# Conformer block with half-step feed-forwards, causal convolution, mLSTM heads and layer norms

A Trainium2 kernel in Tile, and a series of changes to it. Each change is traced through the code, then its result is given.

The activations lie as sixteen feature tiles of 320 columns in SBUF, and the large matrix products multiply them by weight blocks that `Stream` loads in `wraw` chunks over the sync queue and splits into a high and a low `F32R` part. `mm3` issues three TensorE matmuls per block into a PSUM tile of tag `acc`, and ScalarE and VectorE read the finished tile out, mostly into tiles of tag `t`. Side work (normalisation tiles, gates, heads, convolutions) sits as generators in four lanes, and `gemm` steps the head of each lane once every four blocks. The program runs a feed-forward, the mixer, the output projection, a second feed-forward and `last_norm`, which stores `yT`. Tile derives all semaphores from the traced accesses and hands out the slots of each tag in the order of first writes.

## The inputs

The reference program's inputs, by name, type and shape:

~~~text
x_prompt: float32 [1, 256, 2048]
x_sample: float32 [8, 8, 2048]
state_C: float32 [1, 8, 4, 256, 512]
state_n: float32 [1, 8, 4, 256]
state_m: float32 [1, 8, 4]
cache_conv: float32 [1, 8, 30, 2048]
ffn1_w1: float32 [1, 2048, 5632]
ffn1_w3: float32 [1, 2048, 5632]
ffn1_w2: float32 [1, 5632, 2048]
ln1_g: float32 [1, 2048]
ln1_b: float32 [1, 2048]
w_in: float32 [1, 2048, 14344]
b_igate: float32 [1, 4]
b_fgate: float32 [1, 4]
mh_norm_g: float32 [1, 2048]
conv_w: float32 [1, 31, 2048]
conv_b: float32 [1, 2048]
conv_ln_g: float32 [1, 2048]
conv_ln_b: float32 [1, 2048]
w_out: float32 [1, 2048, 2048]
ln2_g: float32 [1, 2048]
ln2_b: float32 [1, 2048]
ffn2_w1: float32 [1, 2048, 5632]
ffn2_w3: float32 [1, 2048, 5632]
ffn2_w2: float32 [1, 5632, 2048]
ln3_g: float32 [1, 2048]
ln3_b: float32 [1, 2048]
~~~

## The kernel

This version passes the check below. Parts that the changes do not touch are left out, as marked.

~~~python
import collections
import functools
import numpy as np
import concourse.bass as bass
import concourse.tile as tile
from concourse import mybir
F32 = mybir.dt.float32
F32R = mybir.dt.float32r
AF = mybir.ActivationFunctionType
ALU = mybir.AluOpType
P = 128
D = 2048
KD = D // P
DFF = 5632
KF = DFF // P
SEQ = 256
NB = 8
NS = 8
TS = NB * NS
T = SEQ + TS
H = 4
DQK = 256
DV = 512
CW = 31
HIST = CW - 1
EPS = 1e-5
ALPHA = 2.0 ** 0.25
NQ = 4
QH = KF // NQ
CB = 8
PB = 4
SEGW = HIST + NS
TILES = (0, P, T - P)
Q0, K0, V0, O0, A0, G0, GA0, GB0 = 0, 8, 16, 32, 48, 64, 80, 96
GATE_COL = 2 * H * DQK + 2 * H * DV
def w_in_schedule():
    def qkv(h):
        return ([("q", 2 * h + j) for j in range(2)] + [("k", 2 * h + j) for j in range(2)]
                + [("v", 4 * h + j) for j in range(4)])
    def oga(h):
        return [x for j in range(4) for x in (("o", 4 * h + j), ("ga", 4 * h + j))]
    others = qkv(0) + qkv(1) + oga(0) + qkv(2) + oga(1) + qkv(3) + oga(2)
    groups = [[("a", 0), ("g", 0), ("a", 1), ("g", 1)]]
    steps = range(2, KD)
    done = 0
    for n, i in enumerate(steps):
        groups += [[("a", i)], [("g", i)]]
        upto = len(others) * (n + 1) // len(steps)
        groups += [[x] for x in others[done:upto]]
        done = upto
    tail = [("gb", j) for j in range(KD)] + oga(3)
    return groups + [[x] for x in tail]
W_IN_BASE = {"q": Q0, "k": K0, "v": V0, "o": O0, "a": A0, "g": G0, "ga": GA0, "gb": GB0}
def ffn_schedule():
    out = []
    for q in range(NQ):
        f0 = q * QH
        rest = list(range(f0, f0 + QH))
        if q == 0:
            out.append(("up", q, rest[:2]))
            rest = rest[2:]
        out += [("up", q, [f]) for f in rest]
        out += [("down", q, [m]) for m in range(KD)]
    return out
def w_out_schedule():
    return [[0, 1, 2, 3]] + [[m] for m in range(4, KD)]
def block_order():
    order = []
    def ffn(n):
        for kind, q, ms in ffn_schedule():
            if kind == "up":
                order.extend((f"ffn{n}_w{j}", k, m) for k in range(KD) for m in ms for j in (1, 3))
            else:
                order.extend((f"ffn{n}_w2", k, m) for m in ms for k in range(q * QH, (q + 1) * QH))
    ffn(1)
    for group in w_in_schedule():
        order.extend(("w_in", k, W_IN_BASE[x] + i) for k in range(KD) for x, i in group)
    for ms in w_out_schedule():
        order.extend(("w_out", k, m) for k in range(KD) for m in ms)
    ffn(2)
    return order
PARAMS = ["ln1_g", "ln1_b", "conv_b", "conv_ln_g", "conv_ln_b", "mh_norm_g", "ln2_g", "ln2_b", "ln3_g", "ln3_b"]
ROWS = 32 + H
R_M, R_K, R_E, R_W, R_N = 0, T, 2 * T, 3 * T, 1024
C_ID, C_TRI, C_BTRI, C_PICK, C_GATE, C_SEL = 0, 128, 256, 320, 352, 360
C_N = C_SEL + H * P
class Stream:
    AHEAD = 3
    RAW_AHEAD = 3
    def __init__(self, nc, pool, src, n_blocks):
        self.nc, self.pool, self.src = nc, pool, src
        self.n_chunks, self.n_parts = n_blocks // CB, n_blocks // PB
        self.raw, self.parts = {}, {}
        self.next_raw = self.next_split = 0
        self.i = 0
    def load(self, pieces=1):
        c = self.next_raw
        self.next_raw += 1
        t = self.pool.tile([P, CB * P], F32, tag="wraw", name="wraw", bufs=4)
        n = CB * P // pieces
        for i in range(pieces):
            s = slice(i * n, (i + 1) * n)
            self.nc.sync.dma_start(out=t[:, s], in_=self.src[c][:, s])
            yield
        self.raw[c] = t
    def _split(self, p):
        nc = self.nc
        c, j = divmod(p, CB // PB)
        raw = self.raw[c][:, j * PB * P:(j + 1) * PB * P]
        if (j + 1) * PB == CB:
            del self.raw[c]
        hi = self.pool.tile([P, PB * P], F32R, tag="whi", name="whi", bufs=5)
        lo = self.pool.tile([P, PB * P], F32R, tag="wlo", name="wlo", bufs=5)
        nc.scalar.activation(hi, raw, AF.Copy)
        nc.vector.tensor_tensor(out=lo, in0=raw, in1=hi.bitcast(F32), op=ALU.subtract)
        self.parts[p] = (hi, lo)
    def advance(self, p):
        while self.next_raw < min(p // (CB // PB) + self.RAW_AHEAD + 1, self.n_chunks):
            for _ in self.load():
                pass
        while self.next_split < min(p + self.AHEAD + 1, self.n_parts):
            self._split(self.next_split)
            self.next_split += 1
    def get(self):
        p, j = divmod(self.i, PB)
        if j == 0:
            self.parts.pop(p - 1, None)
            self.advance(p)
        self.i += 1
        hi, lo = self.parts[p]
        s = slice(j * P, (j + 1) * P)
        return hi[:, s], lo[:, s]
class Kernel:
    TICK = 4
    def __init__(self, tc, a):
        self.tc, self.nc, self.a = tc, tc.nc, a
        self.lanes = [collections.deque() for _ in range(4)]
        self.blocks = 0
    def later(self, gen, lane=0):
        self.lanes[lane].append(gen)
    def step(self, lane):
        if lane:
            try:
                next(lane[0])
            except StopIteration:
                lane.popleft()
    def tick(self):
        for lane in self.lanes:
            self.step(lane)
    def drain(self, lanes, done):
        while not done():
            assert any(self.lanes[i] for i in lanes)
            for i in lanes:
                self.step(self.lanes[i])
    def t(self, name, dtype=F32, shape=None):
        return self.tp.tile(shape or [P, T], dtype, tag="t", name=name)
    def acc(self, n=T):
        return self.ps.tile([P, n], F32, tag="acc", name="acc", bufs=5)
    def sm(self, shape, name):
        return self.ps.tile(shape, F32, tag="sm", name=name, bufs=3)
    def mm3(self, ps, block, xh, xl, first, last):
        hi, lo = block
        mm = self.nc.tensor.matmul
        mm(ps, hi, xh, start=first, stop=False)
        mm(ps, hi, xl, start=False, stop=False)
        mm(ps, lo, xh, start=False, stop=last)
    def gemm(self, accs, xs):
        n = len(xs)
        for k, (xh, xl) in enumerate(xs):
            for ps in accs:
                self.mm3(ps, self.stream.get(), xh, xl, k == 0, k == n - 1)
                self.blocks += 1
                if self.blocks % self.TICK == 0:
                    self.tick()
    def col(self, name, k):
        i = PARAMS.index(name) * KD + k
        return self.par[:, i:i + 1]
    def scol(self, name, factor, k):
        return self.scaled[name, factor][:, k:k + 1]
    def rsqrt(self, r, v):
        nc = self.nc
        t = self.t("rsq")
        nc.scalar.activation(t, v, AF.Ln)
        nc.scalar.activation(r, t, AF.Exp, scale=-0.5)
        nc.scalar.activation(t, r, AF.Square)
        nc.vector.tensor_tensor(out=t, in0=t, in1=v, op=ALU.mult)
        return nc.vector.scalar_tensor_tensor(out=r, in0=t, scalar=-3.0, in1=r, op0=ALU.add, op1=ALU.mult)
    def tanh_half(self, x, bias=None):
        t = self.t("th")
        self.nc.scalar.activation(t, x, AF.Tanh, scale=0.5, **({} if bias is None else {"bias": bias}))
        return t
    def sigmoid(self, x, bias=None):
        t = self.tanh_half(x, bias)
        self.nc.scalar.activation(t, t, AF.Copy, scale=0.5, bias=0.5)
        return t
    def preload_log(self):
        self.tc.keep_in_program_order(self.nc.scalar.preload_act_table_set("natural_log_exp_and_others"))
    def split(self, x, names=("xh", "xl")):
        nc = self.nc
        hi, lo = self.t(names[0], F32R), self.t(names[1], F32R)
        nc.scalar.activation(hi, x, AF.Copy)
        nc.vector.tensor_tensor(out=lo, in0=x, in1=hi.bitcast(F32), op=ALU.subtract)
        return hi, lo
    def total(self, ps, n, x, start=True, stop=True):
        for i, part in enumerate(self.split(x)):
            self.nc.tensor.matmul(ps, self.one_r[n], part, start=start and i == 0, stop=stop and i == 1)
    def ahead(self, j, z, name):
        nc = self.nc
        hi, lo = (self.t(x, F32R, [P, T + 2]) for x in ("eh", "el"))
        g = self.col(name + "_g", j)
        nc.scalar.activation(hi[:, :T], z, AF.Copy, scale=g)
        nc.vector.scalar_tensor_tensor(out=lo[:, :T], in0=z, scalar=g, in1=hi[:, :T].bitcast(F32), op0=ALU.mult, op1=ALU.subtract)
        for x, src in zip((hi, lo), self.gb[name]):
            nc.vector.tensor_copy(x[:, T:], src[:, j, :].bitcast(F32))
        return hi, lo
    def normed(self, ps, norm):
        nc = self.nc
        w = self.mp.tile([P, 2], F32, tag="w2", name="w2", bufs=4)
        nc.vector.tensor_copy(w, ps[:, T:])
        t = self.t("late")
        nc.vector.tensor_tensor(out=t, in0=ps[:, :T], in1=norm.r, op=ALU.mult)
        nc.vector.scalar_tensor_tensor(out=t, in0=norm.mr, scalar=w[:, 0:1], in1=t, op0=ALU.mult, op1=ALU.subtract)
        nc.scalar.activation(t, t, AF.Identity, scale=0.5, bias=w[:, 1:2])
        return t
    def first_group(self, count, norm, name):
        accs = [self.acc(T + 2) for _ in range(count)]
        ys = []
        def tiles():
            for k in range(KD):
                ys.append(self.affine_split(*norm.scaled(k, name)))
                norm.z[k] = None
                yield
        self.later(tiles(), 1)
        self.gemm(accs, norm.early)
        self.drain((1,), lambda: len(ys) == KD)
        norm.early.clear()
        return [self.normed(ps, norm) for ps in accs], ys
    def joined(self, x, name):
        t = self.t(name)
        hi, lo = x
        self.nc.gpsimd.tensor_tensor(out=t, in0=hi.bitcast(F32), in1=lo.bitcast(F32), op=ALU.add)
        return t
    def build(self):
        tc, nc, a = self.tc, self.nc, self.a
        with (
            tc.tile_pool(name="const", bufs=1) as cp,
            tc.tile_pool(name="w", bufs=2) as wp,
            tc.tile_pool(name="t", bufs=72) as tp,
            tc.tile_pool(name="m", bufs=2) as mp,
            tc.tile_pool(name="ps", bufs=2, space=bass.MemoryType.PSUM) as ps,
        ):
            self.tp, self.mp, self.ps = tp, mp, ps
            st = self.stream = Stream(nc, wp, a["wst"], len(block_order()))
            xs = []
            def x(n):
                k = len(xs)
                n = min(n, KD - k)
                raw = mp.tile([P, n * T], F32, tag="c0", name="xraw", bufs=3)
                nc.sync.dma_start(out=raw, in_=a["xT"][:, k * T:(k + n) * T])
                xs.extend(self.split(raw[:, i * T:(i + 1) * T]) for i in range(n))
            x(1)
            for _ in st.load(CB // PB):
                x(1)
            while len(xs) < KD:
                if st.next_raw <= st.RAW_AHEAD:
                    for _ in st.load():
                        pass
                x(2 if len(xs) < 7 else 3)
            self.consts(cp)
            norm = self.ffn(1, xs)
            mix, ys = self.mixer(norm)
            norm = self.out_proj(mix, ys)
            self.last_norm(self.ffn(2, None, norm))
    def consts(self, cp):
        nc, a = self.nc, self.a
        cst = cp.tile([P, C_SEL], F32, name="cst")
        nc.sync.dma_start(out=cst, in_=a["cst"][:, :C_SEL])
        sel = self.mp.tile([ROWS, H * P], F32, tag="c0", name="selraw", bufs=3)
        nc.sync.dma_start(out=sel, in_=a["cst"][:ROWS, C_SEL:])
        self.ident = cst[:, C_ID:C_ID + P]
        self.tri = cst[:, C_TRI:C_TRI + P]
        self.btri = cp.tile([P, P], F32, name="btri")
        nc.vector.memset(self.btri, 0.0)
        nc.sync.dma_start(out=self.btri[P - TS:, P - TS:], in_=a["cst"][:TS, C_BTRI:C_BTRI + TS])
        self.pick = cst[:, C_PICK:C_PICK + NB // 2 * NS]
        self.pick_g = cst[:4 * H, C_GATE:C_GATE + 2 * H]
        self.par = cp.tile([P, len(PARAMS) * KD], F32, name="par")
        nc.sync.dma_start(out=self.par, in_=a["par"])
        self.cw = cp.tile([P, KD, CW], F32, name="cw")
        nc.sync.dma_start(out=self.cw, in_=a["cw"])
        self.wg = cp.tile([P, KD, 2 * H], F32, name="wg")
        nc.sync.dma_start(out=self.wg, in_=a["wg"])
        self.gbias = cp.tile([P, 2 * H], F32, name="gbias")
        nc.sync.dma_start(out=self.gbias, in_=a["gbias"].partition_broadcast(P))
        self.n0 = cp.tile([P, H, 2, NB], F32, name="n0")
        nc.sync.dma_start(out=self.n0, in_=a["n0"])
        self.m0 = cp.tile([H, NB], F32, name="m0")
        nc.sync.dma_start(out=self.m0, in_=a["m0"])
        self.nn = cp.tile([P, H, 2, 1 + NB], F32, name="nn")
        self.ones = cp.tile([P, P], F32, name="ones")
        nc.vector.memset(self.ones, 1.0)
        self.mean_d = cp.tile([P, P], F32, name="mean_d")
        nc.vector.memset(self.mean_d, 1.0 / D)
        self.minus_mean = cp.tile([P, P], F32, name="minus_mean")
        nc.vector.memset(self.minus_mean, -1.0 / D)
        self.one_r = {}
        for n in (1, D, D // 2, DV):
            self.one_r[n] = cp.tile([P, P], F32R, name=f"one_{n}")
            nc.vector.tensor_scalar(self.one_r[n], self.ones, 1.0 / n, None, op0=ALU.mult)
        self.gb = {}
        for n in ("ln1", "ln2"):
            i = PARAMS.index(n + "_g")
            src = self.par[:, i * KD:(i + 2) * KD].rearrange("p (c k) -> p k c", c=2)
            hi, lo = (cp.tile([P, KD, 2], F32R, name=f"{n}_{x}") for x in ("hi", "lo"))
            nc.scalar.activation(hi, src, AF.Copy)
            nc.vector.tensor_tensor(out=lo, in0=src, in1=hi.bitcast(F32), op=ALU.subtract)
            self.gb[n] = hi, lo
        self.scaled = {}
        for f, names in (-0.5, [n for n in PARAMS if n.endswith("_g")]), (-0.125, ["mh_norm_g"]), (0.5, ["conv_ln_b"]):
            for n in names:
                if (n, f) not in self.scaled and not (n == "mh_norm_g" and f == -0.5):
                    t = cp.tile([P, KD], F32, name=f"{n}_scaled")
                    i = PARAMS.index(n) * KD
                    nc.vector.tensor_scalar(t, self.par[:, i:i + KD], f, None, op0=ALU.mult)
                    self.scaled[n, f] = t
        self.ident_r = cp.tile([P, P], F32R, name="ident_r")
        nc.vector.tensor_copy(self.ident_r, self.ident)
        self.sel = cp.tile([ROWS, H * P], F32R, name="sel")
        nc.vector.tensor_copy(self.sel, sel)
        self.kst = []
        for i in range(NB // 2):
            t = cp.tile([P, 2 * DQK], F32R, name=f"kst{i}")
            nc.vector.memset(t.bitcast(F32), 0.0)
            self.kst.append(t)
    def ffn(self, n, xs, norm=None):
        nc = self.nc
        z = [None] * KD
        hs = {}
        new = Norm(self, z, EPS / ALPHA ** 2, "ln1" if n == 1 else None, KD)
        for kind, q, ms in ffn_schedule():
            if kind == "up":
                if xs is None:
                    accs, xs = self.first_group(2 * len(ms), norm, "ln2")
                else:
                    accs = [self.acc() for _ in range(2 * len(ms))]
                    self.gemm(accs, xs)
                for j, f in enumerate(ms):
                    s = self.t("s")
                    nc.scalar.activation(s, accs[2 * j], AF.Silu)
                    hh = self.t("h")
                    nc.vector.tensor_tensor(out=hh, in0=s, in1=accs[2 * j + 1], op=ALU.mult)
                    hs[f] = self.split(hh, ("hh", "hl"))
                    if f == KF - 1:
                        self.preload_log()
                continue
            m, = ms
            if q == 0:
                z[m] = self.joined(xs[m], "z")
            ps = self.acc()
            self.gemm([ps], [hs[f] for f in range(q * QH, (q + 1) * QH)])
            nc.vector.scalar_tensor_tensor(out=z[m], in0=ps, scalar=0.5 / ALPHA, in1=z[m], op0=ALU.mult, op1=ALU.add)
            if q == NQ - 1:
                if m == 0:
                    xs.clear()
                new.add(m)
            if m == KD - 1:
                for f in range(q * QH, (q + 1) * QH):
                    del hs[f]
        new.finish()
        return new
    def last_norm(self, norm):
        nc = self.nc
        by_pe, by_pool = (0, 4, 8, 12), (3, 7, 11, 15)
        z, d = norm.z, {}
        def centre(k):
            eng = nc.gpsimd if k in by_pool else nc.vector
            eng.tensor_tensor(out=z[k], in0=z[k], in1=norm.mean, op=ALU.subtract)
            d[k] = z[k]
        with self.tc.issue_after(norm.sums.ins):
            for k in by_pe:
                d[k] = self.acc()
                nc.tensor.matmul(d[k], self.ident, z[k], start=True, stop=False)
                nc.tensor.matmul(d[k], self.minus_mean, norm.s, start=False, stop=True)
        for k in (3, 7, 1):
            centre(k)
        with self.tc.issue_after(norm.var.ins):
            for k in (2, 5, 6, 9, 11, 15):
                centre(k)
        first = None
        for k in list(d) + [k for k in range(KD) if k not in d]:
            with self.tc.issue_after((norm.last if k in d else first).ins):
                if k not in d:
                    centre(k)
                eng = nc.gpsimd if k in by_pool else nc.vector
                mul = eng.tensor_tensor(out=z[k], in0=d[k], in1=norm.r, op=ALU.mult)
                if eng is nc.vector and first is None:
                    first = mul
                g, b = self.scol("ln3_g", -0.5, k), self.col("ln3_b", k)
                if k % 3 == 1:
                    nc.vector.tensor_scalar(z[k], z[k], g, b, op0=ALU.mult, op1=ALU.add)
                else:
                    nc.scalar.activation(z[k], z[k], AF.Identity, scale=g, bias=b)
                nc.sync.dma_start(out=self.a["yT"][k], in_=z[k])
    def affine_split(self, u, b):
        nc = self.nc
        hi, lo = self.t("xh", F32R), self.t("xl", F32R)
        nc.scalar.activation(hi, u, AF.Identity, bias=b)
        nc.vector.scalar_tensor_tensor(out=lo, in0=u, scalar=b, in1=hi.bitcast(F32), op0=ALU.add, op1=ALU.subtract)
        return hi, lo
    def gates_product(self, ys):
        nc, mp = self.nc, self.mp
        w = mp.tile([P, KD, 2, 2 * H], F32R, tag="wgp", name="wgp", bufs=1)
        nc.scalar.activation(w[:, :, 0, :], self.wg, AF.Copy)
        nc.vector.tensor_tensor(out=w[:, :, 1, :], in0=self.wg, in1=w[:, :, 0, :].bitcast(F32), op=ALU.subtract)
        g8 = self.acc()[:4 * H, :]
        for k, parts in enumerate(ys):
            for i, x in enumerate(parts):
                nc.tensor.matmul(g8, w[:, k].rearrange("p i h -> p (i h)"), x, start=k + i == 0, stop=k == KD - 1 and i == 1)
        self.later(self.gates(g8))
    def gates(self, g8):
        nc, mp = self.nc, self.mp
        mm = nc.tensor.matmul
        row = lambda name: self.t(name)[:H, :]
        grow = self.t("grow")[:4 * H, :]
        nc.scalar.activation(grow, g8, AF.Copy)
        yield
        tp = self.sm([P, 3, 2 * H], "gt")
        for i, o in enumerate(TILES):
            mm(tp[:, i, :], grow[:, o:o + P], self.pick_g, start=True, stop=True)
        gt = mp.tile([P, 3, 2 * H], F32, tag="gt", name="gt", bufs=1)
# ... lines 431 to 433 left out
        sp = mp.tile([P, 3, H], F32, tag="sp", name="sp", bufs=1)
# ... lines 435 to 437 left out
        lf = mp.tile([P, 3, H], F32, tag="lf", name="lf", bufs=1)
# ... lines 439 to 446 left out
        b = mp.tile([P, 3, H], F32, tag="b", name="b", bufs=1)
        acol = mp.tile([P, 3, H], F32, tag="acol", name="acol", bufs=1)
# ... lines 449 to 476 left out
        rows = mp.tile([H, R_N], F32, tag="c0", name="rows", bufs=3)
        mrow, wk, em, wr = (rows[:, o:o + n] for o, n in ((R_M, T), (R_K, T), (R_E, T), (R_W, TS)))
        m0b = self.m0.unsqueeze(2).to_broadcast([H, NB, NS])
        nc.vector.tensor_scalar(mrow[:, :SEQ], cur[:, :SEQ], 0.0, None, op0=ALU.max)
        nc.vector.tensor_tensor(out=seg(mrow[:, SEQ:]), in0=seg(cur[:, SEQ:]), in1=m0b, op=ALU.max)
        nc.vector.tensor_scalar(wk[:, :SEQ], arow[:, :SEQ], mrow[:, SEQ - 1:SEQ], None, op0=ALU.subtract)
        last = seg(mrow[:, SEQ:])[:, :, NS - 1:].to_broadcast([H, NB, NS])
        nc.vector.tensor_tensor(out=seg(wk[:, SEQ:]), in0=seg(arow[:, SEQ:]), in1=last, op=ALU.subtract)
        nc.scalar.activation(wk, wk, AF.Exp)
        nc.vector.tensor_tensor(out=em, in0=brow, in1=mrow, op=ALU.add)
        mnew = mp.tile([H, 1 + NB], F32, tag="mnew", name="mnew", bufs=1)
        nc.vector.tensor_copy(mnew[:, 0:1], em[:, SEQ - 1:SEQ])
        nc.vector.tensor_copy(mnew[:, 1:], seg(em[:, SEQ:])[:, :, NS - 1])
        nc.scalar.activation(em, em, AF.Exp, scale=-1.0)
        nc.vector.tensor_tensor(out=seg(wr), in0=m0b, in1=seg(mrow[:, SEQ:]), op=ALU.subtract)
        nc.scalar.activation(wr, wr, AF.Exp)
        yield
        parts = mp.tile([ROWS, R_N], F32R, tag="parts", name="parts", bufs=1)
        nc.vector.memset(parts.bitcast(F32), 0.0)
        nc.scalar.activation(parts[:H], rows, AF.Copy)
        nc.vector.tensor_tensor(out=parts[32:32 + H], in0=rows, in1=parts[:H].bitcast(F32), op=ALU.subtract)
        self.acol, self.rows = acol, parts
        yield
        nc.sync.dma_start(out=self.a["m_new"], in_=mnew)
    def conv(self, i, acc_a, acc_g, done):
        nc, mp, a = self.nc, self.mp, self.a
        pu = mp.tile([P, HIST + SEQ], F32, tag="pu", name="pu", bufs=2)
        nc.gpsimd.memset(pu[:, :HIST], 0.0)
        us = mp.tile([P, NB, SEGW], F32, tag="us", name="us", bufs=2)
        nc.sync.dma_start(out=us[:, :, :HIST], in_=a["cache"][i])
        sg = self.sigmoid(acc_g)
        three = lambda x: x.rearrange("p (g e) -> p g e", e=NS)
        nc.vector.tensor_tensor(out=pu[:, HIST:], in0=sg[:, :SEQ], in1=acc_a[:, :SEQ], op=ALU.mult)
        nc.vector.tensor_tensor(out=us[:, :, HIST:], in0=three(sg[:, SEQ:]), in1=three(acc_a[:, SEQ:]), op=ALU.mult)
        y = self.t("cy")
        bias = self.col("conv_b", i)
        nc.scalar.activation(y[:, :SEQ], pu[:, :SEQ], AF.Identity, scale=self.cw[:, i, 0:1], bias=bias)
        yield
        yield
        yp = y[:, :SEQ]
        for w in range(1, CW):
            nc.vector.scalar_tensor_tensor(out=yp, in0=pu[:, w:w + SEQ], scalar=self.cw[:, i, w:w + 1], in1=yp, op0=ALU.mult, op1=ALU.add)
            yield
            if w == 3:
                nc.sync.dma_start(out=a["conv_p"][i], in_=pu[:, SEQ:])
                nc.sync.dma_start(out=a["conv_s"][i], in_=us[:, :, NS:])
            if w in (8, 16):
                self.conv_sample(i, us, y, (w // 8 - 1) * NB // 2)
                yield
        nc.scalar.activation(y[:, SEQ:], y[:, SEQ:], AF.Identity, bias=bias)
        done(y)
    def conv_sample(self, i, us, y, b0):
        nc, n = self.nc, NB // 2
        x = self.mp.tile([P, n, NS, CW], F32, tag="taps", name="taps", bufs=1)
        src = us[:, b0:b0 + n, :]
        (part, _), (step, _), _ = src.ap
        win = bass.AP(src.tensor, src.offset, [[part, P], [step, n], [1, NS], [1, CW]])
        taps = self.cw[:, i, :].unsqueeze(1).unsqueeze(1).to_broadcast([P, n, NS, CW])
        nc.vector.tensor_tensor(out=x, in0=win, in1=taps, op=ALU.mult)
        out = y[:, SEQ + b0 * NS:SEQ + (b0 + n) * NS].rearrange("p (g e) -> p g e", e=NS)
        nc.vector.tensor_reduce(out=out, in_=x, axis=mybir.AxisListType.X, op=ALU.add)
    def twofold(self, x, inner):
        nc = self.nc
        c = self.mp.tile([P, NB, 2, 2, NS], F32R, tag="cat", name="cat", bufs=3)
        hi, lo = (c[:, :, :, 0, :], c[:, :, :, 1, :]) if inner else (c[:, :, 0, :, :], c[:, :, 1, :, :])
        x4 = x.rearrange("p (g e) -> p g e", e=NS).unsqueeze(2).to_broadcast([P, NB, 2, NS])
        nc.scalar.activation(hi, x4, AF.Copy)
        nc.vector.tensor_tensor(out=lo, in0=x4, in1=hi.bitcast(F32), op=ALU.subtract)
        return c.rearrange("p b i j e -> p (b i j e)")
    def head(self, h, q, k, v):
# ... lines 547 to 550 left out
        def load(b):
            if b < NB:
                c0[b] = mp.tile([P, 2, DV], F32, tag="c0", name="c0", bufs=3)
                nc.sync.dma_start(out=c0[b], in_=a["C0"][b, h])
        rb = mp.tile([P, R_N], F32, tag="rb", name="rb", bufs=1)
# ... lines 556 to 563 left out
        dt = mp.tile([P, 448], F32, tag="dt", name="dt", bufs=1)
# ... lines 565 to 577 left out
        pt = mp.tile([P, 448], F32, tag="pt", name="pt", bufs=1)
        nc.vector.tensor_tensor(out=pt, in0=dt, in1=sp, op=ALU.mult)
        ph, pl = (mp.tile([P, 448], F32R, tag=x, name=x, bufs=1) for x in ("ph", "pl"))
# ... lines 581 to 588 left out
        for j in range(2):
            nn = self.nn[:, h, j, :]
            nc.vector.tensor_reduce(out=nn[:, 0:1], in_=kw[j][:, :SEQ], axis=mybir.AxisListType.X, op=ALU.add)
            ns = mp.tile([P, NB], F32, tag="ns", name="ns", bufs=2)
# ... lines 593 to 597 left out
        for i, o in enumerate(TILES):
# ... lines 599 to 601 left out
            x = [mp.tile([P, DV], F32R, tag=f"v{p}{i}", name="vt", bufs=1) for p in "hl"]
# ... lines 603 to 610 left out
        kt = [mp.tile([P, 2 * DQK], F32R, tag=f"k{p}", name="kt", bufs=1) for p in "hl"]
# ... lines 612 to 622 left out
        for j in range(2):
            x = mp.tile([P, TS], F32, tag="qs", name="qs", bufs=2)
# ... lines 625 to 629 left out
        for j in range(2):
            x = mp.tile([P, NB, NS], F32, tag="qn0", name="qn0", bufs=2)
# ... lines 632 to 642 left out
        cn = mp.tile([P, 2, DV], F32, tag="c0", name="cn", bufs=3)
# ... lines 644 to 661 left out
        vst = [mp.tile([P, DV], F32R, tag=f"vst{g}", name=f"vst{g}", bufs=1) for g in range(2)]
# ... lines 663 to 674 left out
        st = mp.tile([P, 2, DV], F32, tag="st", name="st", bufs=1)
        def halves(b):
            out = []
            for j in range(2):
                hi = mp.tile([P, DV], F32R, tag="chi", name="chi", bufs=2)
                lo = mp.tile([P, DV], F32R, tag="clo", name="clo", bufs=2)
                nc.scalar.activation(hi, c0[b][:, j, :], AF.Copy)
                nc.vector.tensor_tensor(out=lo, in0=c0[b][:, j, :], in1=hi.bitcast(F32), op=ALU.subtract)
                out.append((hi, lo))
            return out
# ... lines 685 to 708 left out
        for i in range(4):
# ... lines 710 to 723 left out
            yield
        def mean(xs):
            s = self.t("s")
            nc.vector.tensor_tensor(out=s, in0=xs[0], in1=xs[1], op=ALU.add)
            for x in xs[2:]:
                nc.vector.tensor_tensor(out=s, in0=s, in1=x, op=ALU.add)
            return s
# ... lines 731 to 752 left out
    def mixer(self, before):
# ... lines 754 to 756 left out
        norm = Norm(self, cy, EPS)
        parts, pend, so = {}, {}, {}
        mix = [None] * KD
        gated = set()
        ys = None
        def mixed(i):
            if i in so and i in gated:
                x = so.pop(i)
                nc.vector.scalar_tensor_tensor(out=x, in0=cy[i], scalar=0.5, in1=x, op0=ALU.mult, op1=ALU.add)
                cy[i] = None
                mix[i] = self.split(x, ("mh", "ml"))
        def conv_done(i, y):
            cy[i] = y
            norm.add(i)
            if norm.n == KD:
                norm.finish()
                self.later(conv_out(), 1)
        def conv_out():
            for j in range(KD):
                u, b = norm.scaled(j, "conv_ln")
                s = self.sigmoid(u, self.scol("conv_ln_b", 0.5, j))
                nc.vector.scalar_tensor_tensor(out=u, in0=u, scalar=b, in1=s, op0=ALU.add, op1=ALU.mult)
                self.silu_done = j + 1
                yield
        self.silu_done = 0
        for n, group in enumerate(w_in_schedule()):
            if ys is None:
                accs, ys = self.first_group(len(group), before, "ln1")
            else:
                accs = [self.acc() for _ in group]
                self.gemm(accs, ys)
            for (x, i), ps in zip(group, accs):
                if x in "qkv":
                    t = self.t(x)
                    nc.scalar.activation(t, ps, AF.Copy, scale=DQK ** -0.5 if x == "k" else 1.0)
                    h = i // (4 if x == "v" else 2)
                    parts.setdefault((x, h), []).append(t)
                    if x == "v" and i % 4 == 3:
                        self.later(self.head(h, *(parts.pop((y, h)) for y in "qkv")))
                elif x == "a":
                    pend[i] = ps
                elif x == "g":
                    self.later(self.conv(i, pend.pop(i), ps, functools.partial(conv_done, i)), 2 + i % 2)
                    self.step(self.lanes[2 + i % 2])
                elif x == "gb":
                    s = self.tanh_half(ps)
# ... lines 803 to 806 left out
                elif x == "o":
# ... lines 808 to 810 left out
                    hx = hv[i % 4]
                    nc.vector.scalar_tensor_tensor(out=hx, in0=hx, scalar=self.scol("mh_norm_g", -0.125, i), in1=rs, op0=ALU.mult, op1=ALU.mult)
                    nc.vector.scalar_tensor_tensor(out=hx, in0=s, scalar=1.0, in1=hx, op0=ALU.add, op1=ALU.mult)
                else:
                    s = self.tanh_half(ps)
                    hv, _ = self.heads[i // 4]
                    so[i], hv[i % 4] = hv[i % 4], None
                    nc.vector.scalar_tensor_tensor(out=so[i], in0=s, scalar=1.0, in1=so[i], op0=ALU.add, op1=ALU.mult)
                    mixed(i)
            if n == 2:
                self.gates_product(ys)
        return mix, ys
    def out_proj(self, mix, ys):
        nc = self.nc
        nc.sync.dma_start(out=self.a["n_new"], in_=self.nn)
        self.preload_log()
        z = [None] * KD
        norm = Norm(self, z, EPS / ALPHA ** 2, "ln2", 12)
        for m in range(KD):
            z[m] = self.joined(ys[m], "z")
            ys[m] = None
        for ms in w_out_schedule():
            accs = [self.acc() for _ in ms]
            self.gemm(accs, mix)
            for m, ps in zip(ms, accs):
                nc.vector.scalar_tensor_tensor(out=z[m], in0=ps, scalar=1.0 / ALPHA, in1=z[m], op0=ALU.mult, op1=ALU.add)
                norm.add(m)
        mix.clear()
        norm.finish()
        return norm
class Norm:
    HALF = KD // 2
    def __init__(self, k, z, eps, name=None, room=0):
        self.k, self.z, self.nc, self.eps = k, z, k.nc, eps
        self.name, self.room, self.own = name, room, room > 0
        self.s = self.q = self.c = None
        self.early = []
        self.late = False
        self.n, self.done, self.seen = 0, [], set()
    def _add(self, x, y):
        self.nc.vector.tensor_tensor(out=x, in0=x, in1=y, op=ALU.add)
    def _shift(self, j):
        self.nc.vector.tensor_tensor(out=self.z[j], in0=self.z[j], in1=self.c, op=ALU.subtract)
    def _square(self, z):
        t = self.k.t("sq")
        self.nc.scalar.activation(t, z, AF.Square)
        if self.q is None:
            self.q = t
        else:
            self._add(self.q, t)
    def _ahead(self, upto):
        while self.name and len(self.early) < upto:
            j = len(self.early)
            self.early.append(self.k.ahead(j, self.z[j], self.name))
# ... lines 865 to 888 left out
    def add(self, m):
        k, z = self.k, self.z
        if self.n == KD - 1:
            k.drain((1,), lambda: self.late)
        self.n += 1
        self.seen.add(m)
        if self.n <= self.HALF:
            if self.n == 1:
                self.s = k.t("ns")
                k.nc.vector.tensor_copy(self.s, z[m])
            else:
                self._add(self.s, z[m])
            self.done.append(m)
            if self.n == self.HALF:
                k.later(self.center(), 1)
        elif self.c is None:
            self.done.append(m)
        else:
            if not self.own:
                self._shift(m)
            self._add(self.s, z[m])
            self._square(z[m])
            if self.late:
                self._ahead(min(self.n, self.room))
# ... lines 913 to 930 left out
    def scaled(self, j, name):
        nc, k, z = self.nc, self.k, self.z[j]
        nc.vector.tensor_tensor(out=z, in0=z, in1=self.mean, op=ALU.subtract)
        nc.vector.scalar_tensor_tensor(out=z, in0=z, scalar=k.scol(name + "_g", -0.5, j), in1=self.r, op0=ALU.mult, op1=ALU.mult)
        return z, k.col(name + "_b", j)
# ... lines 936 to 975 left out
_OUTS = {
# ... lines 977 to 980 left out
def kernel(**inputs):
# ... lines 982 to 985 left out
    for name, x in _layout(inputs).items():
        arrays[f"in_{name}"] = x
        aps[name] = nc.dram_tensor(f"in_{name}", x.shape, mybir.dt.from_np(x.dtype), kind="ExternalInput").ap()
    for name, shape in _OUTS.items():
        aps[name] = nc.dram_tensor(f"out_{name}", shape, F32, kind="ExternalOutput").ap()
# ... lines 991 to 1011 left out
~~~

## The check

Each version is built for the chip and then run in the instruction-level simulator with its race detector on. The run must end, and the outputs must be finite and agree with the reference within bounds. A version can fail by a data race (a PSUM bank conflict among them), a semaphore race, a deadlock, NaN or inf, wrong values, a read of memory that it has not written, or a refusal by the build. The simulator fills memory that was never written with NaN and refuses most reads of bytes that still belong to an earlier tile. Tile gives a tile its slot at its first write; tiles of one tag take their slots in the order in which the code first writes them, while other ready work may be reordered; a deadlock over slots is found when the kernel is built.

## Change 1, to the kernel above

~~~diff
--- before.py
+++ after.py
@@ -40,8 +40,8 @@
     def oga(h):
         return [x for j in range(4) for x in (("o", 4 * h + j), ("ga", 4 * h + j))]
     others = qkv(0) + qkv(1) + oga(0) + qkv(2) + oga(1) + qkv(3) + oga(2)
-    groups = [[("a", 0), ("g", 0), ("a", 1), ("g", 1)]]
-    steps = range(2, KD)
+    groups = [[("a", 0), ("g", 0), ("a", 1), ("g", 1)], [("a", 2), ("g", 2)]]
+    steps = range(3, KD)
     done = 0
     for n, i in enumerate(steps):
         groups += [[("a", i)], [("g", i)]]
@@ -132,6 +132,7 @@
         return hi[:, s], lo[:, s]
 class Kernel:
     TICK = 4
+    WARM = 13
     def __init__(self, tc, a):
         self.tc, self.nc, self.a = tc, tc.nc, a
         self.lanes = [collections.deque() for _ in range(4)]
@@ -164,9 +165,12 @@
         mm(ps, hi, xh, start=first, stop=False)
         mm(ps, hi, xl, start=False, stop=False)
         mm(ps, lo, xh, start=False, stop=last)
-    def gemm(self, accs, xs):
+    def gemm(self, accs, xs, clear=False):
         n = len(xs)
-        for k, (xh, xl) in enumerate(xs):
+        for k in range(n):
+            xh, xl = xs[k]
+            if clear:
+                xs[k] = None
             for ps in accs:
                 self.mm3(ps, self.stream.get(), xh, xl, k == 0, k == n - 1)
                 self.blocks += 1
@@ -222,19 +226,28 @@
         nc.vector.scalar_tensor_tensor(out=t, in0=norm.mr, scalar=w[:, 0:1], in1=t, op0=ALU.mult, op1=ALU.subtract)
         nc.scalar.activation(t, t, AF.Identity, scale=0.5, bias=w[:, 1:2])
         return t
-    def first_group(self, count, norm, name):
-        accs = [self.acc(T + 2) for _ in range(count)]
+    def first_groups(self, norm, name):
         ys = []
         def tiles():
+            yield
+            yield
             for k in range(KD):
                 ys.append(self.affine_split(*norm.scaled(k, name)))
                 norm.z[k] = None
                 yield
+                if k % 3 == 2:
+                    yield
+        accs = [self.acc(T + 2) for _ in range(4)]
         self.later(tiles(), 1)
         self.gemm(accs, norm.early)
+        yield [self.normed(ps, norm) for ps in accs]
+        del accs
+        accs = [self.acc(T + 2), self.sm([P, T + 2], "acc")]
+        self.gemm(accs, norm.early, True)
         self.drain((1,), lambda: len(ys) == KD)
         norm.early.clear()
-        return [self.normed(ps, norm) for ps in accs], ys
+        yield [self.normed(ps, norm) for ps in accs]
+        yield ys
     def joined(self, x, name):
         t = self.t(name)
         hi, lo = x
@@ -258,6 +271,7 @@
                 raw = mp.tile([P, n * T], F32, tag="c0", name="xraw", bufs=3)
                 nc.sync.dma_start(out=raw, in_=a["xT"][:, k * T:(k + n) * T])
                 xs.extend(self.split(raw[:, i * T:(i + 1) * T]) for i in range(n))
+            self.warm_up()
             x(1)
             for _ in st.load(CB // PB):
                 x(1)
@@ -266,11 +280,16 @@
                     for _ in st.load():
                         pass
                 x(2 if len(xs) < 7 else 3)
-            self.consts(cp)
-            norm = self.ffn(1, xs)
+            norm = self.ffn(1, xs, cp=cp)
             mix, ys = self.mixer(norm)
             norm = self.out_proj(mix, ys)
             self.last_norm(self.ffn(2, None, norm))
+    def warm_up(self):
+        x = self.t("zero", F32R)
+        self.nc.vector.memset(x.bitcast(F32), 0.0)
+        ps = self.sm([P, T], "zero")
+        for i in range(self.WARM):
+            self.nc.tensor.matmul(ps, x[:, :P], x, start=i == 0, stop=i == self.WARM - 1)
     def consts(self, cp):
         nc, a = self.nc, self.a
         cst = cp.tile([P, C_SEL], F32, name="cst")
@@ -332,15 +351,20 @@
             t = cp.tile([P, 2 * DQK], F32R, name=f"kst{i}")
             nc.vector.memset(t.bitcast(F32), 0.0)
             self.kst.append(t)
-    def ffn(self, n, xs, norm=None):
+    def ffn(self, n, xs, norm=None, cp=None):
         nc = self.nc
         z = [None] * KD
         hs = {}
         new = Norm(self, z, EPS / ALPHA ** 2, "ln1" if n == 1 else None, KD)
-        for kind, q, ms in ffn_schedule():
+        first = None if xs else self.first_groups(norm, "ln2")
+        for i, (kind, q, ms) in enumerate(ffn_schedule()):
+            if i == 3 and cp:
+                self.consts(cp)
             if kind == "up":
-                if xs is None:
-                    accs, xs = self.first_group(2 * len(ms), norm, "ln2")
+                if first and i < 2:
+                    accs = next(first)
+                    if i == 1:
+                        xs = next(first)
                 else:
                     accs = [self.acc() for _ in range(2 * len(ms))]
                     self.gemm(accs, xs)
@@ -779,9 +803,12 @@
                 self.silu_done = j + 1
                 yield
         self.silu_done = 0
+        first = self.first_groups(before, "ln1")
         for n, group in enumerate(w_in_schedule()):
-            if ys is None:
-                accs, ys = self.first_group(len(group), before, "ln1")
+            if n < 2:
+                accs = next(first)
+                if n == 1:
+                    ys = next(first)
             else:
                 accs = [self.acc() for _ in group]
                 self.gemm(accs, ys)
@@ -817,7 +844,7 @@
                     so[i], hv[i % 4] = hv[i % 4], None
                     nc.vector.scalar_tensor_tensor(out=so[i], in0=s, scalar=1.0, in1=so[i], op0=ALU.add, op1=ALU.mult)
                     mixed(i)
-            if n == 2:
+            if n == 1:
                 self.gates_product(ys)
         return mix, ys
     def out_proj(self, mix, ys):
~~~

The change splits the first projection after `ln1` and after `ln2` into two passes over `norm.early`, adds warm-up matmuls, regroups the `w_in` schedule and moves `consts` into the first `ffn`. Two things are to be checked: whether the 72 slots of tag `t` suffice while `early`, `z`, `ys` and the `late` tiles overlap, and whether every tile made in `consts` is written before its first read.

`gemm` ticks once per four blocks, so the pass over sixteen `early` pairs with four accumulators makes 16 ticks. Two leading yields and one after every third tile let `tiles()` make at most eleven pairs in them. Tag `t` then holds 32 tiles of `early`, 22 of `ys`, 5 of `z`, and `norm.mean`, `norm.r` and `norm.mr`: 62. Four `late` tiles make 66. In the mixer two `th` and two `cy` make 70; in the second `ffn`, four `hh`/`hl` tiles replace the `late` tiles while `s` and `h` pass through. During the second pass a tick ends the use of four `early` tiles, and a `tiles()` step needs one slot net. The 72 slots suffice.

`ffn_schedule` starts with three "up" entries, [0, 1], [2] and [3], traced before `if i == 3 and cp:`. They use `xs`, `Stream`, `acc` and `t` tiles, and the lanes are empty. `warm_up` reads its own memset tile. The first reader outside `consts` is `Norm`, fed at `q == NQ - 1`. Inside, the `par` load precedes `gb` and `scaled`.

Verdict: it passes the check.

Result: the version passed the check.

## Change 2, on top of change 1

~~~diff
--- before.py
+++ after.py
@@ -269,7 +269,7 @@
                 k = len(xs)
                 n = min(n, KD - k)
                 raw = mp.tile([P, n * T], F32, tag="c0", name="xraw", bufs=3)
-                nc.sync.dma_start(out=raw, in_=a["xT"][:, k * T:(k + n) * T])
+                self.last_x = nc.sync.dma_start(out=raw, in_=a["xT"][:, k * T:(k + n) * T]).ins
                 xs.extend(self.split(raw[:, i * T:(i + 1) * T]) for i in range(n))
             self.warm_up()
             x(1)
@@ -359,7 +359,8 @@
         first = None if xs else self.first_groups(norm, "ln2")
         for i, (kind, q, ms) in enumerate(ffn_schedule()):
             if i == 3 and cp:
-                self.consts(cp)
+                with self.tc.issue_after(self.last_x):
+                    self.consts(cp)
             if kind == "up":
                 if first and i < 2:
                     accs = next(first)
@@ -394,37 +395,27 @@
         return new
     def last_norm(self, norm):
         nc = self.nc
-        by_pe, by_pool = (0, 4, 8, 12), (3, 7, 11, 15)
+        by_pe = (0, 1, 2, 4, 6, 8, 10, 12, 14)
+        by_dve = [k for k in range(KD) if k not in by_pe]
         z, d = norm.z, {}
         def centre(k):
-            eng = nc.gpsimd if k in by_pool else nc.vector
-            eng.tensor_tensor(out=z[k], in0=z[k], in1=norm.mean, op=ALU.subtract)
             d[k] = z[k]
-        with self.tc.issue_after(norm.sums.ins):
-            for k in by_pe:
+            return nc.vector.tensor_tensor(out=z[k], in0=z[k], in1=norm.mean, op=ALU.subtract)
+        with self.tc.issue_after(norm.var.ins):
+            for k in by_dve[:3]:
+                centre(k)
+        prev = norm.last
+        for k in range(KD):
+            if k in by_pe:
                 d[k] = self.acc()
                 nc.tensor.matmul(d[k], self.ident, z[k], start=True, stop=False)
                 nc.tensor.matmul(d[k], self.minus_mean, norm.s, start=False, stop=True)
-        for k in (3, 7, 1):
-            centre(k)
-        with self.tc.issue_after(norm.var.ins):
-            for k in (2, 5, 6, 9, 11, 15):
-                centre(k)
-        first = None
-        for k in list(d) + [k for k in range(KD) if k not in d]:
-            with self.tc.issue_after((norm.last if k in d else first).ins):
+            with self.tc.issue_after(prev.ins):
                 if k not in d:
                     centre(k)
-                eng = nc.gpsimd if k in by_pool else nc.vector
-                mul = eng.tensor_tensor(out=z[k], in0=d[k], in1=norm.r, op=ALU.mult)
-                if eng is nc.vector and first is None:
-                    first = mul
-                g, b = self.scol("ln3_g", -0.5, k), self.col("ln3_b", k)
-                if k % 3 == 1:
-                    nc.vector.tensor_scalar(z[k], z[k], g, b, op0=ALU.mult, op1=ALU.add)
-                else:
-                    nc.scalar.activation(z[k], z[k], AF.Identity, scale=g, bias=b)
-                nc.sync.dma_start(out=self.a["yT"][k], in_=z[k])
+                prev = nc.vector.tensor_tensor(out=z[k], in0=d[k], in1=norm.r, op=ALU.mult)
+            nc.scalar.activation(z[k], z[k], AF.Identity, scale=self.scol("ln3_g", -0.5, k), bias=self.col("ln3_b", k))
+            nc.sync.dma_start(out=self.a["yT"][k], in_=z[k])
     def affine_split(self, u, b):
         nc = self.nc
         hi, lo = self.t("xh", F32R), self.t("xl", F32R)
@@ -527,7 +518,8 @@
         pu = mp.tile([P, HIST + SEQ], F32, tag="pu", name="pu", bufs=2)
         nc.gpsimd.memset(pu[:, :HIST], 0.0)
         us = mp.tile([P, NB, SEGW], F32, tag="us", name="us", bufs=2)
-        nc.sync.dma_start(out=us[:, :, :HIST], in_=a["cache"][i])
+        with self.tc.issue_after(self.last_x):
+            nc.sync.dma_start(out=us[:, :, :HIST], in_=a["cache"][i])
         sg = self.sigmoid(acc_g)
         three = lambda x: x.rearrange("p (g e) -> p g e", e=NS)
         nc.vector.tensor_tensor(out=pu[:, HIST:], in0=sg[:, :SEQ], in1=acc_a[:, :SEQ], op=ALU.mult)
~~~

The change places the constant and `cache` loads behind the last `xT` load and rewrites `last_norm` so that nine tiles are centred on TensorE and all are scaled on VectorE in order. Two things are to be checked: whether nine `acc` tiles can pass through five slots under the `prev` chain, and whether the edges to `last_x` agree with the slot order of tag `c0`.

Each `d[k] = self.acc()` is written by two matmuls and read once, by the multiply `in0=d[k], in1=norm.r` that the same trip traces. The tiles come at `k` = 0, 1, 2, 4, 6, 8, 10, 12 and 14, so the sixth, at 8, takes the slot that the multiply of trip 0 releases. `issue_after(prev.ins)` puts each multiply behind that of the trip before, the first behind `norm.last`; otherwise a multiply waits for its own matmuls or its own `centre`. Every wait, for a slot or by an edge, points to something traced earlier, so five slots turn over. `z[k]` is overwritten only after its matmul has read it.

The `xT` loads carry 1, 1, 1, 2, 2, 3, 3 and 3 tiles: eight `xraw` tiles in three `c0` slots. `self.last_x` ends as the eighth load, which waits for the splits of the fifth. `selraw` is the ninth `c0` tile and waits for those of the sixth. These splits are traced before `consts` and read nothing from it. The edges from the `consts` and `cache` loads run in the same direction.

Verdict: it passes the check.

Result: the version passed the check.

## Change 3, on top of change 2

~~~diff
--- before.py
+++ after.py
@@ -269,7 +269,7 @@
                 k = len(xs)
                 n = min(n, KD - k)
                 raw = mp.tile([P, n * T], F32, tag="c0", name="xraw", bufs=3)
-                self.last_x = nc.sync.dma_start(out=raw, in_=a["xT"][:, k * T:(k + n) * T]).ins
+                nc.sync.dma_start(out=raw, in_=a["xT"][:, k * T:(k + n) * T])
                 xs.extend(self.split(raw[:, i * T:(i + 1) * T]) for i in range(n))
             self.warm_up()
             x(1)
@@ -280,7 +280,8 @@
                     for _ in st.load():
                         pass
                 x(2 if len(xs) < 7 else 3)
-            norm = self.ffn(1, xs, cp=cp)
+            self.consts(cp)
+            norm = self.ffn(1, xs)
             mix, ys = self.mixer(norm)
             norm = self.out_proj(mix, ys)
             self.last_norm(self.ffn(2, None, norm))
@@ -359,8 +360,7 @@
         first = None if xs else self.first_groups(norm, "ln2")
         for i, (kind, q, ms) in enumerate(ffn_schedule()):
             if i == 3 and cp:
-                with self.tc.issue_after(self.last_x):
-                    self.consts(cp)
+                self.consts(cp)
             if kind == "up":
                 if first and i < 2:
                     accs = next(first)
@@ -518,8 +518,7 @@
         pu = mp.tile([P, HIST + SEQ], F32, tag="pu", name="pu", bufs=2)
         nc.gpsimd.memset(pu[:, :HIST], 0.0)
         us = mp.tile([P, NB, SEGW], F32, tag="us", name="us", bufs=2)
-        with self.tc.issue_after(self.last_x):
-            nc.sync.dma_start(out=us[:, :, :HIST], in_=a["cache"][i])
+        nc.sync.dma_start(out=us[:, :, :HIST], in_=a["cache"][i])
         sg = self.sigmoid(acc_g)
         three = lambda x: x.rearrange("p (g e) -> p g e", e=NS)
         nc.vector.tensor_tensor(out=pu[:, HIST:], in0=sg[:, :SEQ], in1=acc_a[:, :SEQ], op=ALU.mult)
~~~

The change calls `consts` before the first `ffn` instead of inside it, and drops the edges that held its loads and the `cache` load behind the last `xT` load. Two things are to be checked: whether `selraw` can take its `c0` slot after the `xraw` tiles without a circular wait, and whether each `us` load still follows all accesses to its slot's earlier tile.

The calls of `x` load 1, 1, 1, 2, 2, 3, 3 and 3 tiles, so eight `xraw` tiles pass through three `c0` slots before `selraw`, the ninth. It takes the slot of the sixth, whose accessors are its load and the `split` calls in `x`. Those need slots of tag `t`, and 32 `xs` tiles with `zero` make 33 of 72. The weight loads in between fill the four `wraw` slots with chunks 0 to 3 and wait for nothing. The slot is released without any instruction of `consts` or `ffn`, and `ffn(1, xs)` leaves `cp` as None, so `consts` runs once.

`us` has two slots. `conv` of index `i` enters lane `2 + i % 2`, and `step` runs only the head of a lane, so two are open at most. The accessors of a `us` tile are its `cache` load, the product into `us[:, :, HIST:]`, two `conv_sample` products and the `conv_s` store, all traced before the next `conv` in that lane starts. Tile's release depends on all of them. The removed edge named only an `xT` load.

Verdict: it passes the check.

Result: the version passed the check.

## Change 4, on top of change 2

~~~diff
--- before.py
+++ after.py
@@ -87,8 +87,8 @@
 class Stream:
     AHEAD = 3
     RAW_AHEAD = 3
-    def __init__(self, nc, pool, src, n_blocks):
-        self.nc, self.pool, self.src = nc, pool, src
+    def __init__(self, nc, pool, src, n_blocks, pace):
+        self.nc, self.pool, self.src, self.pace = nc, pool, src, pace
         self.n_chunks, self.n_parts = n_blocks // CB, n_blocks // PB
         self.raw, self.parts = {}, {}
         self.next_raw = self.next_split = 0
@@ -111,8 +111,9 @@
             del self.raw[c]
         hi = self.pool.tile([P, PB * P], F32R, tag="whi", name="whi", bufs=5)
         lo = self.pool.tile([P, PB * P], F32R, tag="wlo", name="wlo", bufs=5)
-        nc.scalar.activation(hi, raw, AF.Copy)
-        nc.vector.tensor_tensor(out=lo, in0=raw, in1=hi.bitcast(F32), op=ALU.subtract)
+        self.pace.split(
+            nc.scalar.activation(hi, raw, AF.Copy),
+            nc.vector.tensor_tensor(out=lo, in0=raw, in1=hi.bitcast(F32), op=ALU.subtract))
         self.parts[p] = (hi, lo)
     def advance(self, p):
         while self.next_raw < min(p // (CB // PB) + self.RAW_AHEAD + 1, self.n_chunks):
@@ -130,13 +131,45 @@
         hi, lo = self.parts[p]
         s = slice(j * P, (j + 1) * P)
         return hi[:, s], lo[:, s]
+class Pace:
+    def __init__(self, tc):
+        self.tc, self.nc = tc, tc.nc
+        self.seen = 0
+        self.after = {}
+        self.parts = set()
+        self.us = 0.0
+    def look(self):
+        traced = self.nc.cur_bb.bb.instructions
+        for i in traced[self.seen:]:
+            if i.engine in self.after and i.name not in self.parts:
+                info = mybir.DependencyInfo(mybir.DependencyClass.NoSync, mybir.DependencyReason.DATA)
+                self.tc.add_manual_dep(i, self.after[i.engine].name, info, reason="behind the weights")
+                if i.engine == mybir.EngineType.DVE:
+                    n = 1
+                    for _, x in (i.ins if "Reduce" in type(i).__name__ else i.outs)[0].ap[1:]:
+                        n *= x
+                    self.us += (0.14 + n * 0.00107) * (4.0 if "Reciprocal" in type(i).__name__ else 1.0)
+        self.seen = len(traced)
+    def split(self, *made):
+        for x in made:
+            self.parts.add(x.ins.name)
+        self.look()
+        for x in made:
+            self.after[x.ins.engine] = x.ins
+    def spent(self):
+        self.look()
+        us, self.us = self.us, 0.0
+        return us
 class Kernel:
     TICK = 4
-    WARM = 13
+    ROOM = 1.1
+    LANES = (1, 0, 2, 3)
     def __init__(self, tc, a):
         self.tc, self.nc, self.a = tc, tc.nc, a
         self.lanes = [collections.deque() for _ in range(4)]
         self.blocks = 0
+        self.pace = Pace(tc)
+        self.debt = 0.0
     def later(self, gen, lane=0):
         self.lanes[lane].append(gen)
     def step(self, lane):
@@ -146,8 +179,12 @@
             except StopIteration:
                 lane.popleft()
     def tick(self):
-        for lane in self.lanes:
-            self.step(lane)
+        self.debt = max(self.debt + self.pace.spent() - self.ROOM, -self.ROOM)
+        for _ in range(2):
+            for i in self.LANES:
+                if self.debt < 0.0 and self.lanes[i]:
+                    self.step(self.lanes[i])
+                    self.debt += self.pace.spent() + 0.05
     def drain(self, lanes, done):
         while not done():
             assert any(self.lanes[i] for i in lanes)
@@ -263,15 +300,14 @@
             tc.tile_pool(name="ps", bufs=2, space=bass.MemoryType.PSUM) as ps,
         ):
             self.tp, self.mp, self.ps = tp, mp, ps
-            st = self.stream = Stream(nc, wp, a["wst"], len(block_order()))
+            st = self.stream = Stream(nc, wp, a["wst"], len(block_order()), self.pace)
             xs = []
             def x(n):
                 k = len(xs)
                 n = min(n, KD - k)
                 raw = mp.tile([P, n * T], F32, tag="c0", name="xraw", bufs=3)
-                self.last_x = nc.sync.dma_start(out=raw, in_=a["xT"][:, k * T:(k + n) * T]).ins
+                nc.sync.dma_start(out=raw, in_=a["xT"][:, k * T:(k + n) * T])
                 xs.extend(self.split(raw[:, i * T:(i + 1) * T]) for i in range(n))
-            self.warm_up()
             x(1)
             for _ in st.load(CB // PB):
                 x(1)
@@ -280,16 +316,11 @@
                     for _ in st.load():
                         pass
                 x(2 if len(xs) < 7 else 3)
-            norm = self.ffn(1, xs, cp=cp)
+            self.consts(cp)
+            norm = self.ffn(1, xs)
             mix, ys = self.mixer(norm)
             norm = self.out_proj(mix, ys)
             self.last_norm(self.ffn(2, None, norm))
-    def warm_up(self):
-        x = self.t("zero", F32R)
-        self.nc.vector.memset(x.bitcast(F32), 0.0)
-        ps = self.sm([P, T], "zero")
-        for i in range(self.WARM):
-            self.nc.tensor.matmul(ps, x[:, :P], x, start=i == 0, stop=i == self.WARM - 1)
     def consts(self, cp):
         nc, a = self.nc, self.a
         cst = cp.tile([P, C_SEL], F32, name="cst")
@@ -351,16 +382,13 @@
             t = cp.tile([P, 2 * DQK], F32R, name=f"kst{i}")
             nc.vector.memset(t.bitcast(F32), 0.0)
             self.kst.append(t)
-    def ffn(self, n, xs, norm=None, cp=None):
+    def ffn(self, n, xs, norm=None):
         nc = self.nc
         z = [None] * KD
         hs = {}
         new = Norm(self, z, EPS / ALPHA ** 2, "ln1" if n == 1 else None, KD)
         first = None if xs else self.first_groups(norm, "ln2")
         for i, (kind, q, ms) in enumerate(ffn_schedule()):
-            if i == 3 and cp:
-                with self.tc.issue_after(self.last_x):
-                    self.consts(cp)
             if kind == "up":
                 if first and i < 2:
                     accs = next(first)
@@ -518,8 +546,7 @@
         pu = mp.tile([P, HIST + SEQ], F32, tag="pu", name="pu", bufs=2)
         nc.gpsimd.memset(pu[:, :HIST], 0.0)
         us = mp.tile([P, NB, SEGW], F32, tag="us", name="us", bufs=2)
-        with self.tc.issue_after(self.last_x):
-            nc.sync.dma_start(out=us[:, :, :HIST], in_=a["cache"][i])
+        nc.sync.dma_start(out=us[:, :, :HIST], in_=a["cache"][i])
         sg = self.sigmoid(acc_g)
         three = lambda x: x.rearrange("p (g e) -> p g e", e=NS)
         nc.vector.tensor_tensor(out=pu[:, HIST:], in0=sg[:, :SEQ], in1=acc_a[:, :SEQ], op=ALU.mult)
~~~

The change paces lane steps by estimated VectorE time, adds ordering edges behind the weight splits, removes the warm-up and moves `consts` before `ffn`. Two things are to be checked: whether the edges added in `Pace.look` form no cycle with the waits for `whi` and `wlo` slots, and whether `conv` traces its reads of `acc_a` and `acc_g` before later groups need those `acc` slots.

`Pace.look` ties each other ScalarE or VectorE instruction that it finds traced after the first weight split to a split traced earlier on its engine. A split waits for a `whi` or `wlo` slot, which earlier matmuls release. Alone, these edges point only backwards.

`conv` reads `acc_a` and `acc_g` in its first step; 3 and 4 queue behind 1 and 2. From the first step of `conv` 1 to group `g` 5 lie 60 ticks, 66 µs at `ROOM`. At least 18 go to `tiles()`, `normed` and `gates`; a tap costs 0.46, a `conv_sample` 2.45, and lane 3 comes last. Replaying `tick` with the printed VectorE work alone leaves `conv` 1 at tap 27 of 30 and `conv` 2 near tap 10; any further charge only raises `debt`.

So `a` 3, `g` 3, `a` 4, `g` 4 and `a` 5 hold all five `acc` slots, and the first matmul of `g` 5 needs a sixth. The `self.sigmoid(acc_g)` of `conv` 3 is traced over two parts later, behind a split whose `whi` slot is freed only by matmuls of `g` 5. These follow the blocked one. The circle is closed.

Verdict: it deadlocks.

Result: the version deadlocked.

~~~text
DeadlockException: Deadlock detected!
Tile pu_12337 (needed by I-12338, InstMemset from kernel.py::547) is waiting for a slot of tag 'pu' (without tag= or offset=, a tile's tag is its name) of pool 'm' (bufs=2); all of that tag's slots are held by pu_10332, pu_10343.
Tile us_14205 (needed by I-14206, InstDMACopy from kernel.py::549) is waiting for a slot of tag 'us' (without tag= or offset=, a tile's tag is its name) of pool 'm' (bufs=2); all of that tag's slots are held by us_10345, us_12339.
Tile acc_11696 (needed by I-11703, InstMatmult from kernel.py::202) is waiting for a slot of tag 'acc' (without tag= or offset=, a tile's tag is its name) of pool 'ps' (bufs=5); all of that tag's slots are held by acc_10630, acc_10699, acc_11088, acc_11182, acc_11596.
[cut]
~~~
